# A change to a kernel

A Trainium2 kernel in raw Bass. Each change is traced through the code before it is run; then its result is given, and at the end why.

## The inputs

From the reference program:

~~~python
D_MODEL = 2048
BATCH = 1
SEQ = 256
DEPTH = 1
MIX_WIDTH = D_MODEL
DA_WIDTH = MIX_WIDTH // 2
RW_WIDTH = MIX_WIDTH - DA_WIDTH
DA_HEADS = 8
DA_V_DIM = DA_WIDTH // DA_HEADS
DA_QK_DIM = DA_V_DIM // 2
RW_HEAD_SIZE = 64
RW_HEADS = RW_WIDTH // RW_HEAD_SIZE
RW_DECAY_LORA = 64
RW_A_LORA = 64
RW_GATE_LORA = 160
IN_COLS = 3 * DA_WIDTH + 3 * RW_WIDTH
Q_BLOCK = 128
N_GROUPS = 4
EXPERTS_PER_GROUP = 8
N_EXPERTS = N_GROUPS * EXPERTS_PER_GROUP
TOP_K_IN_GROUP = 2
D_EXPERT = 512
MOE_BLOCK = 128
NORM_EPS = 1e-6
LN_X_EPS = 64e-5
kernel_name = 'hybrid_diffattn_rwkv7_hmoe'
_drawn_inputs = setup_inputs
def setup_inputs(seed: int = 0) -> dict:
    key = jax.random.key(seed)
    keys = iter(jax.random.split(key, 48))
    def nrm(shape, scale):
        return scale * jax.random.normal(next(keys), shape, jnp.float32)
    def uni(shape, lo, hi):
        return jax.random.uniform(next(keys), shape, jnp.float32, lo, hi)
    L, D = DEPTH, D_MODEL
    return {
        'x': nrm((BATCH, SEQ, D), 1.0),
        'g_mix': 1.0 + nrm((L, D), 0.02),
        'w_in': nrm((L, D, IN_COLS), D ** -0.5),
        'w_out': nrm((L, MIX_WIDTH, D), MIX_WIDTH ** -0.5),
        'da_lambda_q1': nrm((L, DA_QK_DIM), 0.1),
        'da_lambda_k1': nrm((L, DA_QK_DIM), 0.1),
        'da_lambda_q2': nrm((L, DA_QK_DIM), 0.1),
        'da_lambda_k2': nrm((L, DA_QK_DIM), 0.1),
        'da_subln_g': 1.0 + nrm((L, DA_V_DIM), 0.02),
        'rw_mu_x': uni((L, 3, D), 0.0, 1.0),
        'rw_mu_rkv': uni((L, 3, RW_WIDTH), 0.0, 1.0),
        'rw_w0': uni((L, RW_WIDTH), -2.5, 0.5),
        'rw_w1': nrm((L, D, RW_DECAY_LORA), D ** -0.5),
        'rw_w2': nrm((L, RW_DECAY_LORA, RW_WIDTH), 0.3 * RW_DECAY_LORA ** -0.5),
        'rw_a0': nrm((L, RW_WIDTH), 0.1),
        'rw_a1': nrm((L, D, RW_A_LORA), D ** -0.5),
        'rw_a2': nrm((L, RW_A_LORA, RW_WIDTH), 0.5 * RW_A_LORA ** -0.5),
        'rw_g1': nrm((L, D, RW_GATE_LORA), D ** -0.5),
        'rw_g2': nrm((L, RW_GATE_LORA, RW_WIDTH), RW_GATE_LORA ** -0.5),
        'rw_k_k': 0.85 + nrm((L, RW_WIDTH), 0.02),
        'rw_k_a': 1.0 + nrm((L, RW_WIDTH), 0.02),
        'rw_r_k': nrm((L, RW_HEADS, RW_HEAD_SIZE), 0.1),
        'rw_ln_w': 1.0 + nrm((L, RW_WIDTH), 0.02),
        'rw_ln_b': nrm((L, RW_WIDTH), 0.01),
        'g_ffn': 1.0 + nrm((L, D), 0.02),
        'moe_w_group': nrm((L, D, N_GROUPS), D ** -0.5),
        'moe_b_group': nrm((L, N_GROUPS), 0.01),
        'moe_w_expert': nrm((L, D, N_EXPERTS), D ** -0.5),
        'moe_b_expert': nrm((L, N_GROUPS, EXPERTS_PER_GROUP), 0.01),
        'moe_w_gate': nrm((L, N_EXPERTS, D, D_EXPERT), D ** -0.5),
        'moe_w_up': nrm((L, N_EXPERTS, D, D_EXPERT), D ** -0.5),
        'moe_w_down': nrm((L, N_EXPERTS, D_EXPERT, D), D_EXPERT ** -0.5),
        'g_final': 1.0 + nrm((D,), 0.02),
    }
def setup_inputs(seed=0):
    import zlib
    import numpy as np
    out = dict(_drawn_inputs(seed))
    spreads = {}
    factors = {'rw_k_k': 29.907,
     'rw_k_a': 3.26,
     'rw_ln_w': 4.867,
     'rw_ln_b': 17.551,
     'moe_b_group': 24.093,
     'moe_b_expert': 15.145,
     'g_final': 7.539,
     'da_lambda_k1': 4.476,
     'da_lambda_q2': 4.53,
     'da_subln_g': 8.0,
     'g_ffn': 3.457}
    for name, (base, spread) in spreads.items():
        noise = np.random.default_rng([zlib.crc32(name.encode()), seed]).standard_normal(out[name].shape)
        drawn = base * np.exp(spread * noise) if base else spread * noise
        out[name] = __import__('jax').numpy.asarray(drawn.astype(out[name].dtype))
    for name, factor in factors.items():
        out[name] = (out[name] * factor).astype(out[name].dtype)
    return out
~~~

## The kernel

This version passes the check below. Parts that the changes do not touch are left out, as marked.

~~~python
import math
from contextlib import ExitStack
import concourse.bass as bass
from concourse import mybir
ALU = mybir.AluOpType
ACT = mybir.ActivationFunctionType
AX = mybir.AxisListType
F32 = mybir.dt.float32
I32 = mybir.dt.int32
P = 128
S = 256
D = 2048
TT = S // P
L = 64
NC = S // L
KT = D // P
CW = 512
MW = D // 2
# ... lines 19 to 21 left out
NE, NG, EG = 32, 4, 8
DE = 512
B = 32
# ... lines 25 to 33 left out
    def mark(self, ins):
        ins.then_inc(self.sem, 1)
        self.n += 1
# ... lines 37 to 48 left out
def hybrid_layer(nc, x, g_mix, w_in, w_out, da_lambda_q1, da_lambda_k1, da_lambda_q2, da_lambda_k2, da_subln_g,
# ... lines 50 to 52 left out
    with ExitStack() as ctx:
# ... lines 54 to 57 left out
        ps = ctx.enter_context(nc.psum_tensor("ps", [P, 8, CW], F32))
        ring = sb("ring", [P, MSLOTS * MSLOT])
        res = sb("res", [P, TT, D])
        xT = sb("xT", [P, KT, S])[:, :, :]
        oT = sb("oT", [P, KT, S])[:, :, :]
        wk = sb("wk", [P, 5376])
# ... lines 64 to 87 left out
        def work(off, *shape):
# ... lines 89 to 91 left out
            v = wk[:, off:off + n]
# ... lines 93 to 126 left out
        before = otok.rearrange("p a b -> p (a b)")[:, MW:MW + 4 * S].rearrange("p (a b) -> p a b", a=4)
# ... lines 128 to 194 left out
        rs2 = small[:, 28:30]
# ... lines 196 to 306 left out
        FT = DE // P
        G4 = P // B
# ... lines 309 to 311 left out
        silu, q = place(q, FT, B)
        hT, q = place(q, FT, B)
        pick, q = place(q, TT, P)
        pickg, q = place(q, TT, P)
# ... lines 316 to 318 left out
        yo, q = work(0, G4, CW)
# ... lines 320 to 348 left out
        xtr, q = work(q, 2, 4, P)
        ssb, q = work(q, TT, D // CW)
# ... lines 351 to 357 left out
        late = 5376 - (NG + NE) - 2 * CW
        assert q <= late
        FIFTH = ((res.rearrange("p t d -> p (t d)"), 8), (wk[:, late:late + 2 * CW], 2), (sames[:, :], 1), (masks[:, :], 1),
                 (GpE2[:, :], 1), (oTf[:, KT * S - CW:KT * S], 1), (xtr.rearrange("p a b c -> p (a b c)"), 2))
# ... lines 362 to 365 left out
        m_gf = sem("g_final_landed_spread_copied")
# ... lines 367 to 384 left out
        m_last = [sem(f"last_weights_landed_{c}") for c in range(2)]
        m_lp = sem("last_picks_ready_turned_copied_then_last_columns_copied")
        m_ld = sem("last_up_folded_then_last_columns_then_scattered")
        m_hg = sem("last_columns_added")
        m_hp = sem("first_columns_scaled_by_g_final")
# ... lines 390 to 410 left out
        m_add = sem("scattered_added")
        m_sh = sem("slots_shifted")
        m_fin = sem("moe_finished")
        m_fs = sem("final_squares_summed")
        m_fd = sem("final_std_ready")
        m_redo = sem("final_std_ready_after_further_units")
        m_fo = sem("final_ready")
        wg_t = moe_w_gate.rearrange("a e (p k) n -> p (a e) (k n)", p=P)
        wu_t = moe_w_up.rearrange("a e (p k) n -> p (a e) (k n)", p=P)
        wd_t = moe_w_down.rearrange("a e (p f) n -> p (a e) (f n)", p=P)
        FIRST = MSLOTS + 1
        CYC = 4 * CHUNKS // MSLOTS
        def slot_of(n):
            assert n != FIRST - 1
            return (n + 1) % MSLOTS if n < FIRST else n % MSLOTS
        def landings(n):
            return 1 if 0 <= n < FIRST else (n - FIRST) // MSLOTS + 2
        NB = NE // G4
        def mslot(s, *shape):
            v = ring[:, s * MSLOT:(s + 1) * MSLOT]
            if len(shape) == 3:
                return v.rearrange("p (u k n) -> p u k n", u=shape[0], k=shape[1])
# ... lines 433 to 439 stand in the diff
        QW = HD // G4
        w_in_t = w_in.rearrange("a (k p) n -> p (a k) n", p=P)
        w_out_t = w_out.rearrange("a (k p) n -> p (a k) n", p=P)
        RW0 = 3 * MW
        RB = 3 * MW // CW
        WO = 4 * RB + 4 * MT
        ROW_LOADS = 11
        ROUTER_LOADS = 4 * 3 + 3
        DIST_STEPS = 2 + MT + 3
        SOLVES = ((0, 1), (2,), (3, 4), (5, 6), (7,), (8,), (9,), (10,), (11,))
        DENSE = (4, 2, 2, 3, 2, 3, 2, 3, 3)
        HALVES = (4, 6, 7, 9, 10, 12, 13, 14)
        xn = oT.rearrange("p k s -> p (k s)").rearrange("p (t d) -> p t d", t=TT)
        def load_rows(eng, dst, group):
            at = 0
            for v, n in group:
                if len(v.shape) == 3:
                    v = v.rearrange("a b c -> a (b c)")
                eng.dma_start(dst[at:at + n, :], v.rearrange("a (k p) -> (a k) p", p=P)).then_inc(s_rows, 16)
                at += n
        block = ctx.enter_context(nc.Block())
        @block.sync
        def _(sp):
# ... lines 463 to 468 left out
            for t in range(TT):
                sp.dma_start(res[:, t, :], x[0, t * P:(t + 1) * P, :]).then_inc(s_x[t], 16)
# ... lines 471 to 510 left out
            def load_chunk(s, e, j, done):
                sp.dma_start(mslot(s, 1, MSLOT), (wg_t, wu_t, wd_t)[j][:, e, :]).then_inc(done, 16)
# ... lines 513 to 537 left out
            sp.dma_start(mslot(s, 1, MSLOT)[:, 0, half], wd_t[:, 1, half]).then_inc(m_sixth, 16)
            sp.wait_ge(m_read, 1)
            half = slice(MSLOT // 2, MSLOT)
            sp.dma_start(mslot(s, 1, MSLOT)[:, 0, half], wd_t[:, 1, half]).then_inc(m_ring[s], 16)
# ... lines 542 to 551 left out
            for n in range(MSLOTS + 7 * 4 * CHUNKS, NE * CHUNKS):
# ... lines 553 to 557 left out
                rows_in = wd_t[:, NE - 1, :].rearrange("p (f n) -> p f n", f=FT)
                for fs, cols, done in ((slice(0, FT), slice(0, HD), m_last[0]), (slice(0, 2), slice(HD, D), m_last[1]),
                                       (slice(2, FT), slice(HD, D), m_ring[s])):
                    sp.dma_start(mslot(s, FT, D)[:, fs, cols], rows_in[:, fs, cols]).then_inc(done, 16)
# ... lines 562 to 572 left out
            for n in range(2 * TT):
                t = n // 2
                if n % 2 == 0:
                    sp.wait_ge(m_fo, t + 1)
                    cols = slice(HD, D)
                else:
                    sp.wait_ge(m_fa, t + 1)
                    cols = slice(0, HD)
                sp.dma_start(out[0, t * P:(t + 1) * P, cols], hg[:, t, cols]).then_inc(s_out, 16)
            sp.wait_ge(s_out, 16 * 2 * TT)
        @block.gpsimd
        def _(pool):
# ... lines 585 to 664 left out
            own.mark(g.iota(disti[:, 0:P], pattern=[[1, P]], base=0, channel_multiplier=-1))
            own.mark(g.iota(disti[:, P:3 * P], pattern=[[1, 2 * P]], base=-P, channel_multiplier=-1))
            for h in range(MT):
                own.mark(g.memset(slopes[:, h:h + 1], 8.0 * 2.0 ** (-(h + 1))))
            own.join()
            own.mark(g.tensor_copy(dist, disti))
            own.join()
            own.mark(g.affine_select(out=dist[:, 0:P], in_=dist[:, 0:P], compare_op=ALU.is_ge, fill=NEG, base=0,
                                     pattern=[[-1, P]], channel_multiplier=1))
            own.mark(g.affine_select(out=dist[:, P:3 * P], in_=dist[:, P:3 * P], compare_op=ALU.is_ge, fill=NEG,
                                     base=P, pattern=[[-1, 2 * P]], channel_multiplier=1))
            assert own.n == DIST_STEPS
            pool.wait_ge(s_on, TT)
            g.iota(iotai, pattern=[[0, G4], [1, B]], base=1, channel_multiplier=0).then_inc(m_io, 1)
            pool.wait_ge(m_io, 1)
            g.tensor_copy(iota4, iotai).then_inc(m_io, 1)
            pool.wait_ge(m_lr, 16 * ROUTER_LOADS)
            g.tensor_tensor(wr[:, :, 0:NG], wland[:, 0:KT * NG].rearrange("p (k n) -> p k n", k=KT), bcast(gl, NG),
                            ALU.mult).then_inc(m_wr, 1)
            g.tensor_tensor(wr[:, :, NG:NG + NE], wland[:, KT * NG:].rearrange("p (k n) -> p k n", k=KT), bcast(gl, NE),
                            ALU.mult).then_inc(m_wr, 1)
# ... lines 686 to 692 stand in the diff
            pe.wait_ge(s_mask, 3)
            def turn(k, t):
                return pe.transpose(ps[:, k // 2, (k % 2) * S + t * P:(k % 2) * S + (t + 1) * P],
                                    xn[:, t, k * P:(k + 1) * P], ident[:, :])
            for k in range(KT - 2):
                if k % 8 == 0:
                    pe.wait_ge(s_xn, k // 8 + 1)
                turn(k, 0)
            pe.wait_ge(s_rows, 16 * ROW_LOADS)
            pe.transpose(vec_ps[:, 0:NA_ROWS], rows_a[0:NA_ROWS, :], ident[0:NA_ROWS, 0:NA_ROWS])
            pe.transpose(vec_ps[:, NA_ROWS:NA_ROWS + NB_ROWS], rows_b[0:NB_ROWS, :],
                         ident[0:NB_ROWS, 0:NB_ROWS]).then_inc(s_vecT, 1)
            for k in range(KT - 2):
                if k % 8 == 0:
                    pe.wait_ge(s_xn, k // 8 + 3)
                last = turn(k, 1)
                if k % 2:
                    last.then_inc(s_xt, 1)
            pe.wait_ge(s_vec, 1)
            for k in (KT - 2, KT - 1):
                for t in range(TT):
# ... lines 714 to 1070 left out
            HB = 2 * D // CW
# ... lines 1072 to 1076 left out
            def logits(n):
# ... lines 1078 to 1080 left out
                for c in range(4):
                    k = n // 2 * 4 + c
                    last = mm(ps[:, 6 + n % 2, 0:NG + NE], xtr[:, n % 2, c, :], wr[:, k, :], start=(k == 0),
# ... lines 1084 to 1104 left out
            def gather(n, b, u, picks=2):
                pe.wait_ge(m_s, b * 8 + (2 * u + picks))
                for t in range(TT):
                    for c in range(G4):
# ... lines 1109 to 1117 left out
            def turn_picks(b, cols=slice(0, P)):
                pe.wait_ge(m_sg, b * 8 + 8)
                pe.wait_ge(m_add, b * 8 + 4)
                for t in range(TT):
                    last = pe.transpose(ps[cols, 4, t * P:(t + 1) * P], pickg[:, t, cols], ident[:, :])
                last.then_inc(m_gt, 1)
            def gate_up(s, par, j, kqs=range(4)):
                w = fifth if s is None else [mslot(s, KT, DE)[:, k, :] for k in range(KT)]
                for kq in kqs:
                    for c in range(G4):
# ... lines 1128 to 1131 left out
            def fold(n):
                pe.wait_ge(m_ya, n + 1)
                pe.wait_ge(m_yv, n + 1)
                for c, part in enumerate((partg, partu)):
                    pe.wait_ge(m_p, n * 2 + c + 1)
                    for f in range(FT):
# ... lines 1138 to 1140 left out
            def down(s, fs=range(FT)):
                w = mslot(s, FT, D)
                for f in fs:
                    for c in range(G4):
                        last = mm(ps[c * B:(c + 1) * B, 3, :], hT[:, f, :], w[:, f, c * CW:(c + 1) * CW],
                                  start=(f == 0), stop=(f == FT - 1), tile_position=(0, c * B))
                return last
            def scatter(b, t, rows=slice(0, P), cs=range(G4)):
                for c in cs:
                    pe.wait_ge(m_add, b * 8 + (4 * t + c + 1))
                    mm(ps[:, 4 + c, :], pickT[rows, t, :], yo[rows, c, :], start=True, stop=True).then_inc(m_sc, 1)
            def spread_gain():
                pe.wait_ge(m_gf, 16)
                pe.wait_ge(m_gtc, NB)
                pe.wait_ge(m_add, 8 * (NB - 1) + 4)
                for r in range(8):
                    last = mm(ps[:, 4 + r // 2, (r % 2) * S:(r % 2 + 1) * S], ident[0:8, r:r + 1].broadcast_to([8, P]),
                              grows, start=True, stop=True)
                last.then_inc(m_gf, 1)
            def last_down(h, fs, bank):
                w = mslot(slot_of(CHUNKS * NE - 1), FT, D)
                for f in fs:
                    for c in range(G4):
                        last = mm(ps[c * B:(c + 1) * B, bank, 0:QW], hT[:, f, :],
                                  w[:, f, h * HD + c * QW:h * HD + (c + 1) * QW], start=(f == 0), stop=(f == FT - 1),
                                  tile_position=(0, c * B))
                return last
            def last_scatter(h, t, banks):
                for c in range(G4):
                    rows = slice(c * B, (c + 1) * B)
                    last = mm(ps[:, banks + c, 0:QW], pickg[rows, t, :], yo[rows, h, 0:QW], start=True, stop=True)
                last.then_inc(m_ld, 1)
            def last_expert(landed):
                n, i, par = NE - 1, NB - 1, 1
                pe.wait_ge(m_gf, 18)
                pe.wait_ge(m_gtc, NB)
                pe.wait_ge(m_ya, n + 1)
                pe.wait_ge(m_yv, n + 1)
                early = slice(0, 3 * B)
                scatter(i, 0, early)
                pe.wait_ge(m_xe, n + 1)
                pe.wait_ge(m_lp, TT)
                for t in range(TT):
                    last = pe.transpose(ps[:, 0, t * P:(t + 1) * P], pick[:, t, :], ident[:, :])
                last.then_inc(m_lp, 1)
                pe.wait_ge(m_p, 2 * n + 1)
# ... lines 1187 to 1212 stand in the diff
                last_scatter(1, 1, 4)
            def expert(i, u, last_one, spread=False):
                n = i * 4 + u
                par, nxt = u % 2, (u + 1) % 2
                def landed(j):
                    c = CHUNKS * u + j
                    first = isinstance(i, int) and i == 0
                    if first and c == FIRST - 1:
                        pe.wait_ge(m_five, 16 * len(FIFTH))
                        return None
                    if first and c == FIRST:
                        pe.wait_ge(m_sixth, 16)
                    s = slot_of(c) if first else c % MSLOTS
                    pe.wait_ge(m_ring[s], 16 * landings(c) if first else i * (16 * CYC) + 16 * ((c - FIRST) // MSLOTS + 2))
                    return s
                if last_one:
                    last_expert(landed)
                    return
                gate_up(landed(1), par, 1).then_inc(m_read, 1)
                gather(n + 1, (i + 1) if u == 3 else i, (u + 1) % 4)
                if u == 1:
                    turn_picks(i)
                fold(n)
                turn_tokens(n + 1)
                pe.wait_ge(m_h, n + 1)
                down(landed(2)).then_inc(m_read, 1)
                if spread:
                    spread_gain()
                pe.wait_ge(m_xe, n + 2)
                gate_up(landed(CHUNKS), nxt, 0).then_inc(m_read, 1)
                if u == 3:
                    pe.wait_ge(m_gtc, i + 1)
                    pe.wait_ge(m_ya, n + 2)
                    pe.wait_ge(m_yv, n + 2)
                    for t in range(TT):
                        scatter(i, t)
            gather(0, 0, 0)
            turn_tokens(0)
            pe.wait_ge(m_xe, 1)
            pe.wait_ge(m_ring[slot_of(0)], 16)
            pe.wait_ge(m_cnt, 1)
            gate_up(slot_of(0), 0, 0, (0, 1)).then_inc(m_part, 1)
            gate_up(slot_of(0), 0, 0, (2, 3)).then_inc(m_read, 1)
            for u in range(4):
                expert(0, u, False)
            with pe.Fori(1, NB - 1) as i:
                for u in range(4):
                    expert(i, u, False)
# ... lines 1261 to 1267 stand in the diff
                    with pe.If(units > u):
                        n = u + NE
                        gather(n, u + NB, 0, picks=2 * G4)
                        turn_picks(u + NB, slice(0, B))
                        turn_tokens(n)
                        pe.wait_ge(m_more, u * (16 * CHUNKS) + 16 * CHUNKS)
                        pe.wait_ge(m_xe, n + 1)
                        for j in range(2):
                            gate_up(USLOTS[j], 0, j).then_inc(m_read, 1)
                        fold(n)
                        pe.wait_ge(m_gtc, u + (NB + 1))
                        pe.wait_ge(m_h, n + 1)
                        down(USLOTS[2]).then_inc(m_read, 1)
                        pe.wait_ge(m_ya, n + 2)
                        pe.wait_ge(m_yv, n + 2)
                        for t in range(TT):
                            scatter(u + NB, t, slice(0, B))
                    pe.sem_inc(m_turn, 1)
        @block.scalar
        def _(act):
            a = nc.scalar
# ... lines 1289 to 1295 left out
            for t in range(TT):
                act.wait_ge(s_x[t], 16)
                own.mark(a.activation(junk[:, t, 0:D // 2], res[:, t, 0:D // 2], ACT.Square, accum_out=ss[:, t:t + 1]))
                own.join()
                act.wait_ge(s_hsq, t + 1)
                a.activation(rs[:, t:t + 1], ss[:, t:t + 1], ACT.Sqrt, bias=ssv[:, TT + t:TT + t + 1],
                             scale=1.0 / D).then_inc(s_std, 1)
# ... lines 1303 to 1312 left out
            def rkv_copies(n):
                for c in range(4):
# ... lines 1315 to 1318 left out
                    a.copy(projR[:, one(n * 4 + c), :], ps[:, c, 0:S]).then_inc(s_prA, 1)
# ... lines 1320 to 1325 left out
            a.copy(tta[64:128, :], ps[64:128, 4, 0:S]).then_inc(s_la, 1)
# ... lines 1327 to 1330 left out
            a.copy(tgp, ps[:, 6, 0:S]).then_inc(s_la, 1)
# ... lines 1332 to 1334 left out
            for half in range(2):
# ... lines 1336 to 1340 left out
                for i in range(4):
                    act.wait_ge(s_l2, 12 * half + (MT + i + 1))
                    a.copy(gate[:, 4 * half + i, :], ps[:, 4 * (1 - half) + i, 0:S]).then_inc(s_l3, 1)
# ... lines 1344 to 1356 left out
            def power(q, n):
                act.wait_ge(r_sq, q * 4 + n + 1)
                a.copy(Wm[second, :, :], ps[second, 2, 0:NC * (L + LB)].rearrange("p (c t) -> p c t", c=NC)[:, :, 0:L]).then_inc(r_sqa, 1)
            def merge(q, j):
                act.wait_ge(r_m, q * 2 + j + 1)
                for h, rows in enumerate(both):
                    last = a.copy(Mm[rows, :, :], chunks(ps[rows, 2 * h, 0:S]))
                last.then_inc(r_ma, 1)
            def token_half(q, par, n):
                act.wait_ge(r_tk, q * 3 + 2 - n)
                for h, rows in enumerate(both):
                    last = a.copy(tokss[par][rows, n, :, :].rearrange("p c i -> p (c i)"), ps[rows, 2 * h, S:2 * S])
                last.then_inc(r_tka, 1)
            def token_k(q, par):
                act.wait_ge(r_tk, q * 3 + 3)
                for h, rows in enumerate(both):
                    last = a.copy(tokss[par][rows, 2, :, :].rearrange("p c i -> p (c i)"), ps[rows, 4 + h, S:2 * S])
                last.then_inc(r_tka, 1)
            def last_block_copy(c):
# ... lines 1376 to 1379 left out
                a.copy(projR[:, (RB - 1) * 4 + c, :], ps[:, 6 + c % 2, 0:S]).then_inc(s_prA, 1)
# ... lines 1381 to 1399 left out
            def solve_copy(p, par, k):
# ... lines 1401 to 1403 left out
                if phase < 2:
                    a.copy((Rs, SA)[phase][second, :], at).then_inc(r_sw, 1)
                else:
                    a.activation(Hs[(c + 1) % 2][second, :], at, ACT.Copy, scale=hscs[par][second, c:c + 1]).then_inc(r_sw, 1)
            def qkv_copy(p, par, c):
# ... lines 1409 to 1412 left out
                a.copy(projA[:, one(p * 3 + c), :], ps[:, 6 + (par + c) % 2, 0:S]).then_inc(s_paA, 1)
# ... lines 1414 to 1421 left out
            def pair(p, par, prep=True):
# ... lines 1423 to 1444 left out
                a.copy(oT[second, one(p + MT), :], ps[second, 3, 0:S]).then_inc(r_yw, 1)
                token_k(q, qar)
                qkv_copy(p, par, 2)
            def last_pair(p, par):
# ... lines 1449 to 1457 left out
                a.copy(oT[second, one(p + MT), :], ps[second, 3, 0:S]).then_inc(r_yw, 1)
# ... lines 1459 to 1462 left out
            def head_v(h):
                act.wait_ge(t_vt, h + 1)
                a.copy(vtoks[h % 2].rearrange("p a b -> p (a b)"), ps[:, 6, 0:S]).then_inc(t_vta, 1)
# ... lines 1466 to 1480 left out
            for h in range(MT):
                act.wait_ge(t_at, h + 1)
                a.copy(aT.rearrange("p a b -> p (a b)"), ps[:, 6, 0:3 * P]).then_inc(t_ata, 1)
# ... lines 1484 to 1498 left out
            act.dma_start(grows, g_final.rearrange("(a d) -> a d", a=8)).then_inc(m_gf, 16)
            act.sem_inc(m_add, 4)
# ... lines 1501 to 1503 left out
            for n in range(2 * D // CW):
# ... lines 1505 to 1510 left out
                a.copy(xtr[:, n % 2, :, :].rearrange("p a b -> p (a b)"), ps[:, n % 4, :]).then_inc(m_xa, 1)
            act.wait_ge(m_sm, 1)
            a.activation(rs, ss, ACT.Sqrt, bias=eps6, scale=1.0 / D).then_inc(m_sd, 1)
# ... lines 1514 to 1517 left out
            def tokens(n):
                act.wait_ge(m_g, n + 1)
                a.copy(xg, ps[:, 0, :]).then_inc(m_xg, 1)
            def turned_picks(b, rows=slice(0, P)):
                act.wait_ge(m_gt, b + 1)
                a.copy(pickT[rows, :, :].rearrange("p a b -> p (a b)"), ps[rows, 4, 0:S]).then_inc(m_gtc, 1)
            def gate_sum(n):
                act.wait_ge(m_read, n * CHUNKS + 1)
                a.copy(partg.rearrange("p (f q) -> p f q", f=FT),
                       ps[:, 1, :].rearrange("p (q f) -> p f q", f=FT)).then_inc(m_p, 1)
            def up_sum(n):
                act.wait_ge(m_read, n * CHUNKS + 2)
                a.copy(partu.rearrange("p (f q) -> p f q", f=FT),
                       ps[:, 2, :].rearrange("p (q f) -> p f q", f=FT)).then_inc(m_p, 1)
            def sums(n):
                gate_sum(n)
                up_sum(n)
            def gates(n):
                act.wait_ge(m_sel, n + 1)
                a.activation(silu, ps[:, 3, 0:FT * 2 * B].rearrange("p (f c b) -> p f c b", c=2, b=B)[:, :, 0, :],
                             ACT.Silu).then_inc(m_sil, 1)
            def outputs(n, u):
                act.wait_ge(m_read, n * CHUNKS + CHUNKS)
                a.copy(yo[u * B:(u + 1) * B, 0, :], ps[0:B, 3, :])
                a.copy(yo[u * B:(u + 1) * B, 1, :], ps[B:2 * B, 3, :]).then_inc(m_ya, 1)
            def last_square(h, t):
                k = 2 * h + t
                act.wait_ge(m_hg, k + 1)
                if h:
                    act.wait_ge(m_fs, k - 1)
                a.activation(lastsq[:, t * HD:(t + 1) * HD], res[:, t, h * HD:(h + 1) * HD], ACT.Square,
# ... lines 1549 to 1556 stand in the diff
                act.wait_ge(m_sel, n + 1)
                a.activation(silu.rearrange("p f b -> p (f b)"), ps[:, 3, 0:FT * B], ACT.Silu).then_inc(m_sil, 1)
                up_sum(n)
                own.mark(a.activation(small[:, 31:32], eps6, ACT.Sqrt))
                act.wait_ge(m_ld, 2)
                a.copy(yo[:, 0, 0:QW], ps[:, 3, 0:QW]).then_inc(m_lp, 1)
                act.wait_ge(m_read, NE * CHUNKS)
                a.copy(yo[:, 1, 0:QW], ps[:, 2, 0:QW]).then_inc(m_lp, 1)
                act.sem_inc(m_ya, 1)
                last_square(0, 0)
                last_square(0, 1)
                for t in range(TT):
                    last_square(1, t)
                    act.wait_ge(m_fs, TT + t + 1)
                    act.wait_ge(m_sm, t + 2)
                    a.activation(rs[:, t:t + 1], ssl[:, t, 1:2], ACT.Sqrt, bias=ssv[:, t:t + 1],
                                 scale=1.0 / D).then_inc(m_fd, 1)
            def expert(i, u, last_one):
                if last_one:
                    last_expert()
                    return
                n = i * 4 + u
                sums(n)
                tokens(n + 1)
                if u == 1:
                    turned_picks(i)
                gates(n)
                outputs(n, u)
            tokens(0)
            with act.Fori(0, NB - 1) as i:
                for u in range(4):
                    expert(i, u, False)
            act.wait_ge(m_tab, 1)
# ... lines 1590 to 1595 stand in the diff
                        n = u + NE
                        tokens(n)
                        turned_picks(u + NB, slice(0, B))
                        sums(n)
                        gates(n)
                        outputs(n, 0)
                    act.sem_inc(m_turn, 1)
                act.wait_ge(m_fin, 1)
                for t in range(TT):
                    act.wait_ge(m_fs, 2 * TT + t)
                    a.activation(lastsq, res[:, t, :], ACT.Square, accum_out=ss[:, t:t + 1]).then_inc(m_fs, 1)
                    act.wait_ge(m_fs, 2 * TT + t + 1)
                    a.activation(rs[:, t:t + 1], ss[:, t:t + 1], ACT.Sqrt, bias=eps6, scale=1.0 / D).then_inc(m_redo, 1)
            for t in range(TT):
                act.wait_ge(m_hp, t + 1)
                act.wait_ge(m_rc, t + 1)
                a.activation(hg[:, t, 0:HD], hg[:, t, 0:HD], ACT.Copy, scale=rs2[:, t:t + 1]).then_inc(m_fa, 1)
        @block.vector
        def _(dve):
            v = nc.vector
            own = Tally(dve, v_own)
            lastk = mixB.rearrange("p (t a) b -> p t (a b)", t=TT)
            for t in range(TT):
                dve.wait_ge(s_x[t], 16)
                own.mark(v.tensor_tensor_reduce(out=lastk[:, t, D // 2:D], in0=res[:, t, D // 2:D], in1=res[:, t, D // 2:D],
# ... lines 1621 to 1623 left out
                v.tensor_scalar(ssv[:, TT + t:TT + t + 1], ssv[:, t:t + 1], 1.0 / D, 1e-6, ALU.mult, ALU.add).then_inc(s_hsq, 1)
                dve.wait_ge(s_std, t + 1)
                own.mark(v.reciprocal(rs2[:, t:t + 1], rs[:, t:t + 1]))
                own.join()
                for half in (slice(0, D // 2), slice(D // 2, D)):
                    v.tensor_scalar(xn[:, t, half], res[:, t, half], rs2[:, t:t + 1], None, ALU.mult).then_inc(s_xn, 1)
# ... lines 1630 to 1912 left out
            def add_rwkv_tile(n):
# ... lines 1914 to 1918 left out
                v.tensor_tensor(natural(t, j), paired(res[:, t, j * CW:(j + 1) * CW]), paired(ps[:, 4 + t, :]),
# ... lines 1920 to 1983 left out
            for n in range(2 * D // CW):
# ... lines 1985 to 2004 left out
            dve.wait_ge(m_ss, 2 * D // CW + 1)
            v.tensor_reduce(ss, ssb, AX.X, ALU.add).then_inc(m_sm, 1)
            dve.wait_ge(m_sd, 1)
            own.mark(v.reciprocal(rs2, rs))
# ... lines 2009 to 2011 left out
            for t in range(TT):
                own.mark(v.scalar_tensor_tensor(lg[:, t, :], ps[:, 6 + t, 0:NG + NE], rs2[:, t:t + 1], br, ALU.mult,
# ... lines 2014 to 2032 left out
            def pick_tokens(e0):
                for u in range(G4):
                    for t in range(TT):
                        v.tensor_scalar(pick[:, t, u * B:(u + 1) * B], iota4[:, 0:B], slot[:, t, one(e0 + u)],
                                        rs2[:, t:t + 1], ALU.is_equal, ALU.mult).then_inc(m_s, 1)
            def gate_picks(e0):
                for u in range(G4):
                    for t in range(TT):
                        v.tensor_scalar(pickg[:, t, u * B:(u + 1) * B], iota4[:, 0:B], slot[:, t, one(e0 + u)],
                                        gk[:, t, one(e0 + u)], ALU.is_equal, ALU.mult).then_inc(m_sg, 1)
            def hidden(n):
                dve.wait_ge(m_sil, n + 1)
                v.tensor_tensor(hT, silu, ps[:, 3, 0:FT * 2 * B].rearrange("p (f c b) -> p f c b", c=2, b=B)[:, :, 1, :],
                                ALU.mult).then_inc(m_h, 1)
            def outputs(n, u):
                dve.wait_ge(m_read, n * CHUNKS + CHUNKS)
                v.tensor_copy(yo[u * B:(u + 1) * B, 2, :], ps[2 * B:3 * B, 3, :])
                v.tensor_copy(yo[u * B:(u + 1) * B, 3, :], ps[3 * B:4 * B, 3, :]).then_inc(m_yv, 1)
            def add(b, first=False):
                for t in range(TT):
                    for c in range(G4):
                        dve.wait_ge(m_sc, b * 8 + (4 * t + c + 1))
                        at = res[:, t, c * CW:(c + 1) * CW]
                        if first:
                            v.tensor_tensor(paired(at), natural(t, c), paired(ps[:, 4 + c, :]), ALU.add).then_inc(m_add, 1)
                        else:
                            v.tensor_tensor(at, at, ps[:, 4 + c, :], ALU.add).then_inc(m_add, 1)
# ... lines 2060 to 2074 left out
            op(v.tensor_tensor(gt1, gt1, pgrp, ALU.mult))
            op(v.reciprocal(gt1, gt1))
            op(v.tensor_tensor(gt2, gt1, m2, ALU.mult))
            own.mark(v.tensor_tensor(oh1, oh1, rows(gt1, NE), ALU.mult))
            own.mark(v.tensor_tensor(oh2, oh2, rows(gt2, NE), ALU.mult))
            own.join()
            op(v.tensor_tensor(gk, oh1, oh2, ALU.add))
            gate_picks(0)
            own.mark(v.tensor_scalar(thr, iota4[:, 0:XB], float(B), None, ALU.mult))
            own.join()
            over = scratch[:, 0:NE * XB].rearrange("p (a b) -> p a b", a=NE)
            op(v.tensor_tensor(over, bcast(more, XB), thr.unsqueeze(1).broadcast_to([P, NE, XB]), ALU.is_gt))
            op(v.tensor_reduce(more, over, AX.X, ALU.add))
            op(v.tensor_tensor_scan(upto_, ones[:, 0:NE], more, 0.0, ALU.mult, ALU.add))
            op(v.tensor_tensor(cmp_, upto_.unsqueeze(1).broadcast_to([P, UNITS, NE]), bcast(iota4[:, 0:UNITS], NE),
                               ALU.is_lt))
            own.mark(v.tensor_reduce(unit_e[:, 0:UNITS], cmp_, AX.X, ALU.add))
            own.join()
            op(v.tensor_scalar(unit_e[:, 0:UNITS], unit_e[:, 0:UNITS], float(NE - 1), None, ALU.min))
            op(v.tensor_copy(unit_e[:, UNITS:UNITS + 1], upto_[:, NE - 1:NE]))
            op(v.tensor_tensor(cmp_, cmp_, more.unsqueeze(1).broadcast_to([P, UNITS, NE]), ALU.mult))
            op(v.tensor_reduce(befo, cmp_, AX.X, ALU.add))
            op(v.tensor_tensor(befo, iota4[:, 0:UNITS], befo, ALU.subtract))
            op(v.tensor_scalar(unit_off, befo, float(B), None, ALU.mult))
            v.tensor_copy(unit_i, unit_e).then_inc(m_tab, 1)
            def last_add(h, t, banks):
                dve.wait_ge(m_ld, 2 * h + t + 3)
                at = res[:, t, h * HD:(h + 1) * HD].rearrange("p (c q) -> p c q", c=G4)
                v.tensor_tensor(at, at, ps[:, banks:banks + G4, 0:QW], ALU.add).then_inc(m_hg, 1)
            def first_squares(t):
                dve.wait_ge(m_fs, t + 1)
                v.tensor_scalar(ssv[:, t:t + 1], ssl[:, t, 0:1], 1.0 / D, 1e-6, ALU.mult, ALU.add).then_inc(m_sm, 1)
            def last_expert():
                n = NE - 1
                dve.wait_ge(m_g, n + 1)
                for t in range(TT):
                    v.tensor_scalar(pick[:, t, :], iota4, slot[:, t, n:n + 1], gk[:, t, n:n + 1], ALU.is_equal,
                                    ALU.mult).then_inc(m_lp, 1)
                add(NB - 1)
                dve.wait_ge(m_sil, n + 1)
                dve.wait_ge(m_ld, 1)
                v.tensor_tensor(hT.rearrange("p f b -> p (f b)"), silu.rearrange("p f b -> p (f b)"),
                                ps[:, 1, 0:FT * B], ALU.mult).then_inc(m_h, 1)
                dve.sem_inc(m_yv, 1)
                last_add(0, 0, 4)
                last_add(0, 1, 4)
                last_add(1, 0, 0)
                first_squares(0)
                last_add(1, 1, 4)
                first_squares(1)
            def expert(i, u, last_batch):
                n = i * 4 + u
                if last_batch and u == 3:
                    last_expert()
                    return
                hidden(n)
                turned(n + 1, (u + 1) % 2)
                outputs(n, u)
                if u == 2 and not last_batch:
                    pick_tokens(i * 4 + 4)
                    gate_picks(i * 4 + 4)
                if u == 3:
                    add(i, first=isinstance(i, int) and i == 0)
            for u in range(4):
                expert(0, u, False)
            with dve.Fori(1, NB - 1) as i:
                for u in range(4):
                    expert(i, u, False)
            dve.wait_ge(m_tab, 1)
            units = dve.value_load(unit_i[0:1, UNITS:UNITS + 1], min_val=0, max_val=UNITS)
            for u in range(4):
                expert(NB - 1, u, True)
            dve.wait_ge(m_add, 8 * NB + 4)
            with dve.If(units > 0):
                dve.wait_ge(m_fd, TT)
                dve.wait_ge(m_hp, TT)
                with dve.Fori(0, UNITS) as u:
                    with dve.If(units > u):
                        e = dve.value_load(unit_i[0:1, bass.ds(u, 1)], min_val=0, max_val=NE - 1)
                        for t in range(TT):
                            v.tensor_tensor(shifted[:, t:t + 1], slot[:, t, bass.ds(e, 1)], unit_off[:, bass.ds(u, 1)],
                                            ALU.subtract).then_inc(m_sh, 1)
                        dve.wait_ge(m_sh, u * TT + TT)
                        for t in range(TT):
                            v.tensor_scalar(pick[:, t, 0:B], iota4[:, 0:B], shifted[:, t:t + 1], rs2[:, t:t + 1],
                                            ALU.is_equal, ALU.mult).then_inc(m_s, 1)
                            v.tensor_scalar(pickg[:, t, 0:B], iota4[:, 0:B], shifted[:, t:t + 1], gk[:, t, bass.ds(e, 1)],
                                            ALU.is_equal, ALU.mult).then_inc(m_sg, 1)
                        dve.sem_inc(m_s, 2 * (G4 - 1))
                        dve.sem_inc(m_sg, 2 * (G4 - 1))
                        turned(u + NE, 0)
                        hidden(u + NE)
                        outputs(u + NE, 0)
                        add(u + NB)
                        dve.wait_ge(m_add, u * 8 + (8 * NB + 12))
                        dve.sem_inc(m_turn, 1)
# ... lines 2171 to 2177 stand in the diff
            for t in range(TT):
# ... lines 2179 to 2185 stand in the diff
        'rw_k_a', 'rw_r_k', 'rw_ln_w', 'rw_ln_b', 'g_ffn', 'moe_w_group', 'moe_b_group', 'moe_w_expert',
        'moe_b_expert', 'moe_w_gate', 'moe_w_up', 'moe_w_down', 'g_final']
_OUTS = [((1, S, D), 'float32')]
def kernel(**inputs):
    import numpy as _np
    import concourse.bacc as _bacc
    from concourse import mybir as _mybir
    from concourse.bass_utils import run_bass_kernel_spmd as _run
    nc = _bacc.Bacc("TRN2", target_bir_lowering=False, num_devices=1)
    arrays, args = {}, []
    for name in _INS:
        a = _np.ascontiguousarray(inputs[name])
        arrays[f"in_{name}_dram"] = a
        args.append(nc.dram_tensor(f"in_{name}_dram", a.shape, _mybir.dt.from_np(a.dtype), kind="ExternalInput").ap())
    for i, (shape, dtype) in enumerate(_OUTS):
        dt = _mybir.dt.from_np(_np.dtype(dtype))
        args.append(nc.dram_tensor(f"out_{i}_dram", shape, dt, kind="ExternalOutput").ap())
    hybrid_layer(nc, *args)
    r = _run(nc, [arrays], core_ids=[0])
    got = tuple(r.results[0][f"out_{i}_dram"] for i in range(len(_OUTS)))
    return got[0]
~~~

## The check

Each version is built for the chip and then run in the instruction-level simulator with its race detector on. The run must end, and the outputs must be finite and agree with the reference within bounds. A version can fail by a data race, a semaphore race, a deadlock, NaN or inf, wrong values, a read of memory that it has not written, or a refusal by the build. The simulator fills memory that was never written with NaN and refuses most reads of bytes that still belong to an earlier tile. The race detector takes semaphore waits and drains, with what follows from them, as order. Queue order serves between TensorE's matmuls and transposes, except in the row-tile case below; on another engine it does not order a compute instruction's write after an earlier compute instruction's read, whatever the distance. It also counts as data races, when nothing orders them, two engines on one PSUM bank and 32-partition quadrant, reads included; two matmuls from different row tiles of one tiling mode into one bank and quadrant; and two Pool instructions in which different Q7 cores both read or both write the same 16 partitions, the cores being counted from each operand's start partition. A wait on an engine's compute instruction covers its earlier compute instructions. Most reads of SBUF or PSUM bytes last written under another tensor's name are refused, padding included.

## Change 1, to the kernel above

~~~diff
--- before.py
+++ after.py
@@ -433,7 +433,7 @@
             return v.rearrange("p (f n) -> p f n", f=shape[0])
         HD = D // 2
         grows = Gs[0:8, :]
-        gfin = mslot(0, FT, D)[:, 0, :]
+        gfin = (wk[:, late:late + HD], xtr.rearrange("p a b c -> p (a b c)"))
         lastsq = mslot(0, FT, D)[:, 1, :]
         hg = mslot(0, FT, D)[:, 2:2 + TT, :]
         USLOTS = (1, 2, 3)
@@ -686,7 +686,7 @@
             pool.wait_ge(m_gf, 18)
             for t in range(TT):
                 pool.wait_ge(m_hg, t + 1)
-                g.tensor_tensor(hg[:, t, 0:HD], res[:, t, 0:HD], gfin[:, 0:HD], ALU.mult).then_inc(m_hp, 1)
+                g.tensor_tensor(hg[:, t, 0:HD], res[:, t, 0:HD], gfin[0], ALU.mult).then_inc(m_hp, 1)
         @block.tensor
         def _(pe):
             mm = pe.matmul
@@ -1187,26 +1187,24 @@
                 for f in range(FT):
                     last = mm(ps[:, 3, f * B:(f + 1) * B], partg[:, f * P:(f + 1) * P], fold32[:, :], start=True, stop=True)
                 last.then_inc(m_sel, 1)
-                scatter(i, 1, early, (0, 1))
+                scatter(i, 1, early)
                 gate_up(landed(1), par, 1).then_inc(m_read, 1)
-                scatter(i, 1, early, (2,))
                 pe.wait_ge(m_p, 2 * n + 2)
                 for f in range(FT):
                     last = mm(ps[:, 1, f * B:(f + 1) * B], partu[:, f * P:(f + 1) * P], fold32[:, :], start=True, stop=True)
                 last.then_inc(m_ld, 1)
-                scatter(i, 1, early, (3,))
                 pe.wait_ge(m_h, n + 1)
                 pe.wait_ge(m_last[0], 16)
                 last_down(0, range(FT), 3).then_inc(m_ld, 1)
-                pe.wait_ge(m_last[1], 16)
-                last_down(1, (0, 1), 2)
                 pe.wait_ge(m_lp, TT + 3)
                 pe.wait_ge(m_add, 8 * NB + 4)
                 last_scatter(0, 0, 4)
+                pe.wait_ge(m_last[1], 16)
+                last_down(1, (0, 1), 2)
+                pe.wait_ge(m_hg, 1)
+                last_scatter(0, 1, 4)
                 landed(2)
                 last_down(1, (2, 3), 2).then_inc(m_read, 1)
-                pe.wait_ge(m_hg, 1)
-                last_scatter(0, 1, 4)
                 pe.wait_ge(m_lp, TT + 4)
                 last_scatter(1, 0, 0)
                 pe.wait_ge(m_hg, 2)
@@ -1261,7 +1259,7 @@
             pe.wait_ge(m_tab, 1)
             units = pe.value_load(unit_i[0:1, UNITS:UNITS + 1], min_val=0, max_val=UNITS)
             for u in range(4):
-                expert(NB - 1, u, u == 3, spread=(u == 2))
+                expert(NB - 1, u, u == 3, spread=(u == 1))
             with pe.If(units > 0):
                 pe.wait_ge(m_hg, 4)
                 with pe.Fori(0, UNITS) as u:
@@ -1549,8 +1547,6 @@
                              accum_out=ssl[:, t, h:h + 1]).then_inc(m_fs, 1)
             def last_expert():
                 n = NE - 1
-                act.wait_ge(m_gf, 17)
-                a.copy(gfin, ps[:, 4:8, :].rearrange("p a b -> p (a b)")).then_inc(m_gf, 1)
                 gate_sum(n)
                 act.wait_ge(m_lp, TT + 1)
                 a.copy(pickg.rearrange("p a b -> p (a b)"), ps[:, 0, 0:S]).then_inc(m_lp, 1)
@@ -1590,6 +1586,10 @@
             units = act.value_load(unit_i[0:1, UNITS:UNITS + 1], min_val=0, max_val=UNITS)
             for u in range(4):
                 expert(NB - 1, u, u == 3)
+                if u == 1:
+                    act.wait_ge(m_gf, 17)
+                    a.copy(gfin[0], ps[:, 4:6, :].rearrange("p a b -> p (a b)"))
+                    a.copy(gfin[1], ps[:, 6:8, :].rearrange("p a b -> p (a b)")).then_inc(m_gf, 1)
             with act.If(units > 0):
                 with act.Fori(0, UNITS) as u:
                     with act.If(units > u):
@@ -2171,7 +2171,7 @@
                     dve.sem_inc(m_turn, 1)
                 dve.sem_inc(m_fin, 1)
                 for t in range(TT):
-                    own.mark(v.tensor_tensor(hg[:, t, 0:HD], res[:, t, 0:HD], gfin[:, 0:HD], ALU.mult))
+                    own.mark(v.tensor_tensor(hg[:, t, 0:HD], res[:, t, 0:HD], gfin[0], ALU.mult))
                 own.join()
                 dve.wait_ge(m_redo, TT)
             dve.wait_ge(m_gf, 18)
@@ -2179,7 +2179,7 @@
                 dve.wait_ge(m_fd, t + 1)
                 v.reciprocal(rs2[:, t:t + 1], rs[:, t:t + 1]).then_inc(m_rc, 1)
                 dve.wait_ge(m_rc, t + 1)
-                v.scalar_tensor_tensor(hg[:, t, HD:D], res[:, t, HD:D], rs2[:, t:t + 1], gfin[:, HD:D], ALU.mult,
+                v.scalar_tensor_tensor(hg[:, t, HD:D], res[:, t, HD:D], rs2[:, t:t + 1], gfin[1], ALU.mult,
                                        ALU.mult).then_inc(m_fo, 1)
 _INS = ['x', 'g_mix', 'w_in', 'w_out', 'da_lambda_q1', 'da_lambda_k1', 'da_lambda_q2', 'da_lambda_k2', 'da_subln_g',
         'rw_mu_x', 'rw_mu_rkv', 'rw_w0', 'rw_w1', 'rw_w2', 'rw_a0', 'rw_a1', 'rw_a2', 'rw_g1', 'rw_g2', 'rw_k_k',
~~~

### Trace

1. Hunks in order.
   - `gfin` moves from slot 0 of `ring` to a pair: `wk[:, late:late + HD]` and the flattened `xtr`.
   - Pool's product reads `gfin[0]`.
   - PE `last_expert`: `scatter(i, 1, early)` is issued whole before `gate_up(landed(1))`. `last_scatter(0, 0, 4)` moves before `last_down(1, (0, 1), 2)`, and `last_scatter(0, 1, 4)` before `landed(2)`. Banks 2 to 7; `m_add`, `m_sc`, `m_ld`, `m_hg`, `m_last`.
   - `spread_gain` runs at u == 1 of the last batch, not u == 2; banks 4 to 7, `m_gf`.
   - ACT: the wait for `m_gf` 17 and the copy leave `last_expert`. Two copies follow `expert(NB - 1, 1, ...)`.
   - DVE: two reads become `gfin[0]` and `gfin[1]`.

2. Shapes. `late` = 5376 − 36 − 1024 = 4316 and HD = 1024, so the first half is `wk` 4316 to 5340. That ends where the last 36 columns begin. `xtr` is 2·4·128 = 1024 columns. `assert q <= late` puts what `work` gave out below 4316, so the halves are disjoint. `ps[:, 4:6, :]` flattens to 1024 columns. With grows[r] spread at bank 4 + r//2, r = 0..3 fill banks 4 and 5 with gains 0 to 1023, and r = 4..7 fill 6 and 7 with the rest. `gfin[0]` serves columns 0:HD and `gfin[1]` serves HD:D. Each SBUF operand is legal for Pool and DVE; only ACT reads PSUM.

3. Do the new bytes still hold something live? Both ranges are in `FIFTH`, weights of chunk FIRST − 1. `USLOTS` and slot 0 imply MSLOTS = 4, so this is c = 4 with CHUNKS = 3: batch 0, u = 1, j = 1. PE waits `m_five`, reads them, and much later issues the spread whose last matmul makes `m_gf` 17. The Trainium skill's TensorE page says matmuls complete in program order, so ACT's `act.wait_ge(m_gf, 17)` covers that read and, through PE, the DMA landing.

4. Could a lasting buffer share the bytes? `partg`, `partu`, the token buffers, `hT` and `silu` are all written for expert 0, before chunk 4 is read in expert 1. An overlap would already spoil the fifth weights. `pickT` is first written after that read, and `shifted` later still. Their placement is left out. The `work(q, ...)` chain gives consecutive offsets, and no printed line places either on `xtr` or `late`. All views of `wk` carry one tensor's name. No printed overlap.

5. Spread at i = 7, u = 1, n = 29. PE order: `gate_up`, `gather(30, ...)`, `turn_picks(7)`, `fold(29)`, `turn_tokens(30)`, `down`, `spread_gain`. It waits for `m_gf` 16, `m_gtc` 8 and `m_add` 60. ACT's `turned_picks(7)` in the same expert gives `m_gtc` 8 after `m_gt` 8, already issued. `m_add` is 4 + 7·8 = 60 after batch 6. No wait looks ahead to something behind the spread.
   - Is bank 4 still being read? `m_gtc` 8 covers ACT's copy to `pickT`, and `m_add` 60 covers DVE's adds from banks 4 to 7.

6. Between the spread and `last_expert`, PE now runs a whole further expert (u = 2): does that write banks 4 to 7? `gather` goes to the bank that `tokens` reads, `ps[:, 0, :]`. Gate and up are banks 1 and 2; fold and down are bank 3. `turn_picks` and `scatter` do not run at u == 2.
   - `turn_tokens(31)` is left out. At u == 2 the earlier version issued it, then the full spread into banks 4 to 7, and only then waited `pe.wait_ge(m_xe, n + 2)`. `hidden` precedes `turned` on DVE, so `m_h` does not prove the turned tokens read. They therefore cannot be in 4 to 7 without having been overwritten. `last_expert` also waits `m_xe` before writing bank 0, which fits bank 0. The question closes.

7. Does ACT stall? After `outputs(29, 1)` it waits for `m_gf` 17, which needs only PE's down of 29 and the waits of step 5. PE's next wait, `m_xe` 31, comes from DVE's `turned(30)`, which does not need this ACT copy. ACT copies, makes `m_gf` 18, and enters u = 2. The first copy has no increment; the wait on the second covers it. PE's `pe.wait_ge(m_gf, 18)` in `last_expert` still stands before `scatter(i, 0, early)`, so the overwrite of banks 4 to 7 is ordered after the ACT reads.

8. The removed ACT wait and copy: did they protect slot 0? Slot 0 last holds chunk 92, the down weights of expert 30 (3·30 + 2), read by PE before `last_expert`. `hg` is written by Pool after `m_hg` 1, and `lastsq` by ACT after `m_hg` 1. `m_hg` 1 needs `m_ld` 3, which PE gives after that read. Slots 1 to 3 serve the further units. Ordered.

9. `scatter(i, 1, early)` before `gate_up(landed(1))`: it waits `m_add` 61 to 64, the four adds of t = 0. DVE's `last_expert` issues `m_lp` twice after `m_g` 32, then `add(7)`, which needs only `m_sc`. PE has scattered t = 0 by then. After the four scatters `m_sc` reaches 64 and DVE makes `m_add` 68. DVE asks for `m_sil` and `m_ld` 1 only later, and PE then supplies `m_ld` 1. No cycle.
   - `yo` columns are rewritten by ACT only after `m_ld` 2, later than all early scatters.

10. New tail. `m_lp`: DVE 2, PE 3, ACT `pickg` 4, `yo` half 0 gives 5. PE waits TT + 3 = 5. ACT's copy needs `m_ld` 2, from `last_down(0, ...)`, issued before, plus `m_read` for up, also before. `m_add` 68 holds. `last_scatter(0, 0, 4)` makes `m_ld` 3, DVE's `last_add(0, 0, 4)` makes `m_hg` 1, and PE has meanwhile waited `m_last[1]`, a DMA not tied to these steps by any printed line. Then `last_scatter(0, 1, 4)` overwrites banks 4 to 7 after `m_hg` 1, `m_ld` 4. `last_down(1, (2, 3), 2)` makes the last `m_read`; ACT makes `m_lp` 6. `m_ld` 5 and 6 follow. The order of the `m_ld` values still matches `2 * h + t + 3`.

11. Bank 2 now has its group opened by f = 0, 1, with `last_scatter(0, 1, 4)` between, then f = 2, 3. The Trainium skill's PSUM page says a first matmul clears bits only in its own bank and the quadrants it writes. The scatter touches banks 4 to 7, so the partial sum survives. Bank 2's earlier up sums were read before `m_p` 2n + 2. In each last scatter, row tile c goes to its own bank `banks + c`, so no two row tiles meet in one bank. The write to banks 0 to 3 follows `m_lp` 6, after ACT read banks 2 and 3.

12. Final reads. Pool waits `m_gf` 18. In the units branch DVE reads `gfin[0]` after `m_hp` 2, and Pool had waited 18. The last product waits 18 itself. The units loop rewrites neither `wk` range in any printed line, and `m_gf` has one meeting for 17 and one for 18.

13. Weighing: the riskiest access is ACT's late read of banks 4 to 7 while PE runs on. It closes on `pe.wait_ge(m_gf, 18)` and on no bank 4 to 7 write at u == 2. The remaining doubt is the unseen placement of small buffers near `xtr`. The forecast is a pass.

Verdict before the run: it passes the check (chance of passing: 88 in 100).

### Result

The version passed the check. It also gave the right result on a Trainium2 chip.

## Why change 1 passed

A near version failed with a data race:

~~~text
PsumBankConflict: PSUM bank conflict (core 0): DVE READ(ps) and the earlier PE WRITE(ps) both use PSUM bank 4, partitions 0-31, and nothing orders them: the earlier instruction is PE instruction #4825 and engine DVE is only synchronized with PE instructions through #4824.
Prior Instruction I-4923 :  PE Matmult out=[dt.float32@ps_set+2304:[[4096, 128], [1, 256]]] in=[dt.float32@wk_set:[[5376, 32], [1, 256]], dt.float32@oT_set+2688:[[4096, 32], [1, 128]]] start_tensor_calc=True stop_tensor_calc=True tile_size=(32, 128) tile_position=(0, 0) 
[cut]
~~~

From that version to this one:

~~~diff
--- before.py
+++ after.py
@@ -1166,8 +1166,8 @@
                                   tile_position=(0, c * B))
                 return last
-            def last_scatter(h, t):
+            def last_scatter(h, t, banks):
                 for c in range(G4):
                     rows = slice(c * B, (c + 1) * B)
-                    last = mm(ps[:, 4 + c, t * QW:(t + 1) * QW], pickg[rows, t, :], yo[rows, h, 0:QW], start=True, stop=True)
+                    last = mm(ps[:, banks + c, 0:QW], pickg[rows, t, :], yo[rows, h, 0:QW], start=True, stop=True)
                 last.then_inc(m_ld, 1)
             def last_expert(landed):
@@ -1199,14 +1199,15 @@
                 pe.wait_ge(m_lp, TT + 3)
                 pe.wait_ge(m_add, 8 * NB + 4)
-                last_scatter(0, 0)
-                last_scatter(0, 1)
+                last_scatter(0, 0, 4)
                 pe.wait_ge(m_last[1], 16)
                 last_down(1, (0, 1), 2)
+                pe.wait_ge(m_hg, 1)
+                last_scatter(0, 1, 4)
                 landed(2)
                 last_down(1, (2, 3), 2).then_inc(m_read, 1)
                 pe.wait_ge(m_lp, TT + 4)
-                for t in range(TT):
-                    pe.wait_ge(m_hg, t + 1)
-                    last_scatter(1, t)
+                last_scatter(1, 0, 0)
+                pe.wait_ge(m_hg, 2)
+                last_scatter(1, 1, 4)
             def expert(i, u, last_one, spread=False):
                 n = i * 4 + u
@@ -2097,8 +2098,8 @@
             op(v.tensor_scalar(unit_off, befo, float(B), None, ALU.mult))
             v.tensor_copy(unit_i, unit_e).then_inc(m_tab, 1)
-            def last_add(h, t):
+            def last_add(h, t, banks):
                 dve.wait_ge(m_ld, 2 * h + t + 3)
                 at = res[:, t, h * HD:(h + 1) * HD].rearrange("p (c q) -> p c q", c=G4)
-                v.tensor_tensor(at, at, ps[:, 4:4 + G4, t * QW:(t + 1) * QW], ALU.add).then_inc(m_hg, 1)
+                v.tensor_tensor(at, at, ps[:, banks:banks + G4, 0:QW], ALU.add).then_inc(m_hg, 1)
             def first_squares(t):
                 dve.wait_ge(m_fs, t + 1)
@@ -2116,9 +2117,9 @@
                                 ps[:, 1, 0:FT * B], ALU.mult).then_inc(m_h, 1)
                 dve.sem_inc(m_yv, 1)
-                last_add(0, 0)
-                last_add(0, 1)
-                last_add(1, 0)
+                last_add(0, 0, 4)
+                last_add(0, 1, 4)
+                last_add(1, 0, 0)
                 first_squares(0)
-                last_add(1, 1)
+                last_add(1, 1, 4)
                 first_squares(1)
             def expert(i, u, last_batch):
~~~

The easiest place to break is banks 4 to 7 in the tail, where PE scatters and DVE adds alternate. `last_scatter(0, 0, 4)` makes `m_ld` 3, which releases `last_add(0, 0, 4)`. The next write there, `last_scatter(0, 1, 4)`, stands behind `pe.wait_ge(m_hg, 1)`, so DVE has finished reading. `last_scatter(1, 0, 0)` goes to banks 0 to 3, which `last_add(0, 1, 4)` does not read, and `last_scatter(1, 1, 4)` waits for `m_hg` 2.

The near version issued `last_scatter(0, 0)` and `last_scatter(0, 1)` back to back, in different columns of the same banks. The message puts the write at element 2304 = 4·512 + 256: bank 4, the t = 1 half. DVE is ordered only through PE #4824, likely the last scatter of t = 0, which raised `m_ld` to 3. #4825 is then the first of t = 1, and the read is likely `last_add(0, 0)`.

The deciding rule is in the check and on the PSUM page: two engines may not use one bank and quadrant unordered, even in disjoint columns. The skill page reports that such overlap raises an error on trn2.

The moved gain copy holds too: `pe.wait_ge(m_gf, 18)` stands before `scatter(i, 0, early)`.

The trace in hindsight. Step 10 decided it: it orders `last_scatter(0, 1, 4)` after `m_hg` 1, the ordering that the near version lacked. Steps 5 to 7 close the moved spread and copy. Step 11 names only the ACT reads of banks 2 and 3 before the write to banks 0 to 3; bank 0 closes by `m_lp` 4 and bank 1 by `m_h` 32, both already waited for. Step 3 inferred MSLOTS = 4 and CHUNKS = 3, step 4 rested on left-out placement, and step 6 inferred where `turn_tokens` writes. The pass settles, for the paths that the simulator ran, the doubt about small buffers near `xtr`; the correct chip result agrees with it.

To carry over. When scatters or copies are moved among shared PSUM banks, check for each new write that the other engine's last read of the same bank and quadrant is waited for, even when the columns are disjoint.
